# A change to a kernel

A Trainium2 kernel in raw Bass. Each change is traced through the code before it is run; then its result is given, and at the end why.

## The inputs

From the reference program:

~~~python
D_MODEL = 1024
BATCH = 1
SEQ = 256
DEPTH = 2
CHUNK = 64
Q_BLOCK = 128
N_A_LAYERS = DEPTH // 2
N_B_LAYERS = DEPTH - N_A_LAYERS
CONV_WIDTH = 31
D_FF = 4 * D_MODEL
N_HEADS = 8
QK_NOPE_DIM = 128
QK_ROPE_DIM = 64
QK_HEAD_DIM = QK_NOPE_DIM + QK_ROPE_DIM
V_HEAD_DIM = 128
Q_LORA_RANK = 384
KV_LORA_RANK = 256
ROPE_BASE = 10000.0
RMS_EPS = 1e-6
LN_EPS = 1e-5
HEAD_DIM = 64
ROPE_DIM = HEAD_DIM // 4
ROPE_THETA = 500000.0
N_FOX_HEADS = 8
N_DSA_HEADS = 8
N_MOBA_HEADS = D_MODEL // HEAD_DIM
DSA_KV_RANK = 128
DSA_NOPE_DIM = HEAD_DIM - ROPE_DIM
DSA_V_DIM = HEAD_DIM
N_IDX_HEADS = 4
IDX_DIM = 64
DSA_TOPK_MAX = 256
MOBA_BLOCK = 256
MOBA_TOPB_MAX = 3
D_FF_2 = 2816
CONV_WIDTH_2 = 3
MOBA_Q_CHUNK = 16
EPS = 1e-6
N_EVEN = (DEPTH + 1) // 2
N_ODD = DEPTH // 2
FOX_WIDTH = N_FOX_HEADS * HEAD_DIM
DSA_WIDTH = N_DSA_HEADS * HEAD_DIM
EVEN_IN_DIM = sum(EVEN_SIZES)
ODD_IN_DIM = 3 * N_MOBA_HEADS * HEAD_DIM
_drawn_inputs = setup_inputs
def setup_inputs(seed=0):
    out = dict(first_inputs(seed))
    for name, value in second_inputs(seed + 1).items():
        if name != "x":
            out[name + "_2"] = value
    return out
def setup_inputs(seed=0):
    import zlib
    import numpy as np
    out = dict(_drawn_inputs(seed))
    spreads = {}
    factors = {'conv_b_pw1': 2.865,
     'conv_ln_b': 2.749,
     'mla_q_norm_g': 3.315,
     'attn_norm_2': 8.0,
     'ffn_norm_2': 8.0,
     'final_norm_2': 2.91,
     'b_fox_f_2': 5.232,
     'g_ckv_2': 8.0,
     'w_uk_2': 2.951,
     'conv_b_2': 8.0}
    for name, (base, spread) in spreads.items():
        noise = np.random.default_rng([zlib.crc32(name.encode()), seed]).standard_normal(out[name].shape)
        drawn = base * np.exp(spread * noise) if base else spread * noise
        out[name] = __import__('jax').numpy.asarray(drawn.astype(out[name].dtype))
    for name, factor in factors.items():
        out[name] = (out[name] * factor).astype(out[name].dtype)
    return out
~~~

## The kernel

This version passes the check below. Parts that the changes do not touch are left out, as marked.

~~~python
from contextlib import ExitStack
import numpy as np
import concourse.bass as bass
from concourse import mybir
P = 128
D = 1024
T = 256
DC = D // P
TT = T // P
D_FF = 4096
FC = D_FF // P
D_FF2 = 2816
# ... lines 13 to 19 left out
U_RING = 4
# ... lines 21 to 84 left out
STREAM = [("pw1", 4), ("pw2", 2), ("ff1_0", 8), ("ff2_0", 8), ("kv", 1), ("dq", 1), ("ukv", 1), ("uq", 2),
          ("wo", 2), ("ff1_1", 8), ("ff2_1", 8), ("even", 6), ("oute", 2), ("up_0", 11), ("down_0", 8),
          ("odd", 6), ("outo", 2), ("up_1", 11), ("down_1", 8)]
FIRST = {}
UNITS = 0
for _name, _n in STREAM:
    FIRST[_name] = UNITS
# ... lines 92 to 199 left out
def conformer_mla_fox_dsa_moba_kernel(nc, w_stream, vec_dram, const_dram, x_dram, pos_dram, out_dram):
    with ExitStack() as ctx:
# ... lines 202 to 251 left out
        glu_parts = probs[:].rearrange("p b n -> p (b n)").bitcast(F16).rearrange("p (b h t) -> p b h t", b=U_RING, h=2)
# ... lines 253 to 288 left out
        u_shifted = [sem(f"u_shifted_{b}") for b in range(U_RING)]
        conv_product = sem("conv_product")
        u_written = [sem(f"u_written_{i}") for i in range(2)]
# ... lines 292 to 386 left out
                    if whole:
                        found.append((c, c % 2 if hd >= latent else (7, 3)[c % 2], hd))
            return found
        def length(kind):
            H, latent = KINDS[kind]["heads"], KINDS[kind]["latent"]
            return H + OUT_LAG + 1 + UP_LAG * (latent < H)
        ROPES = {"mla": [(kT, 8), (qT, 8), (qT, 9), (qT, 10), (qT, 11)],
                 "even": [(qT, c) for c in (8, 9, 10, 11, 4, 5, 6, 7)],
                 "odd": [(b, c) for c in range(8) for b in (qT, kT)]}
        ROPE_AT = {"mla": 0, "even": 5, "odd": 13}
        def swap_bank(name, at):
            return 4 + at % 2 if name == "mla" else 2
        o_in = (f_hi[:, 0:DC], f_lo[:, 0:DC])
        def even_place(n):
            return {0: (qT, 8), 1: (qT, 9), 2: (qT, 10), 3: (qT, 11), 4: (kT, 4), 5: (qT, 0), 6: (kT, 0), 7: (qT, 1),
                    8: (kT, 1), 9: (qT, 2), 12: (kT, 2), 13: (qT, 4), 14: (qT, 5), 15: (qT, 6), 18: (qT, 7), 19: (qT, 3),
                    20: (kT, 3)}.get(n)
        def even_bank(n):
            return n if n < 3 else (n - 3) % 2
        def glu_bank(j):
            return 2 * (j % 4)
        def conv_bank(c):
            return c % 7
        def hidden_bank(i, n):
            return n if isinstance(i, int) and i == 0 and n < RING + 2 else n % RING
        def wait_from(engine, semaphore, value):
            if not isinstance(value, int) or value > 0:
                engine.wait_ge(semaphore, value)
        block = ctx.enter_context(nc.Block())
        @block.sync
        def _(sp):
            gains, early = VCOL["taps"], CCOL["mla_mask"]
            def first_half(g, signal):
                at = slice(HALF * (g % 2), HALF * (g % 2) + HALF)
                sp.dma_start(staged[:, g // 2, at], w_stream[g // 2, :, at]).then_inc(signal, 16)
            sp.dma_start(vec[:, 0:gains], vec_dram[:, 0:gains]).then_inc(early_loaded, 16)
            first_half(0, landed_early[0])
            sp.dma_start(h[:], x_dram).then_inc(x_loaded, 16)
            first_half(1, landed[0])
            first_half(2, landed_early[1])
            first_half(3, landed[1])
            sp.wait_ge(early_loaded, 16)
            sp.dma_start(cst[:, 0:early], const_dram[:, 0:early]).then_inc(early_loaded, 16)
            sp.wait_ge(early_loaded, 32)
            sp.dma_start(vec[:, gains:], vec_dram[:, gains:]).then_inc(early_loaded, 16)
            def stream(first, end, columns):
                def unit(i, u):
                    sp.wait_ge(lo_split, i * 4 + (2 * u - 2))
                    sp.dma_start(staged[:, u % 2:u % 2 + 1, 0:columns],
                                 w_stream[bass.ds(i * 2 + u, 1), :, 0:columns].rearrange("u p n -> p u n")).then_inc(
                        landed[u % 2], 16)
                with sp.Fori(0, (end - first) // 2) as i:
                    unit(i, first)
                    unit(i, first + 1)
                if (end - first) % 2:
                    unit(0, end - 1)
            def write_glu(c):
                sp.wait_ge(u_lo_ready, c + 1)
# ... lines 445 to 451 stand in the diff
                for j in range(PACK):
                    sp.dma_start(shifted[c % U_RING].rearrange("p r h t -> p r (h t)")[CPART * j:CPART * j + CPART, :,
                                                                                       0:U_ROW - PACK],
                                 by_group[:, :, j:j + U_ROW - PACK]).then_inc(u_shifted[c % U_RING], 16)
            def early_unit(u):
                sp.wait_ge(lo_split, 2 * u - 2)
                sp.dma_start(staged[:, u % 2, :], w_stream[u]).then_inc(landed[u % 2], 16)
            early_unit(2)
            early_unit(3)
# ... lines 461 to 474 stand in the diff
            sp.dma_start(posi[:], pos_dram).then_inc(late_loaded, 16)
            at = 8
            for layer in range(2):
                down = FIRST[f"down_{layer}"]
                stream(at, down, UNIT)
                at = down + dict(STREAM)[f"down_{layer}"]
                stream(down, at, D_FF2)
            for c in range(DC):
                sp.wait_ge(out_written, c + 1)
                sp.dma_start(out_dram[:, c, :], xn[:, c, :]).then_inc(stored, 16)
            sp.wait_ge(stored, 16 * DC)
        @block.tensor
        def _(pe):
            def weights(s, o, n):
                return w_hi[:, s, o:o + n], w_lo[:, s, o:o + n]
            def features(out, s, o, kc, xh, xl, fresh=None, home=None):
                for c in range(kc):
                    if fresh:
                        fresh(c)
                    at = slice(o + P * c, o + P * c + P)
                    wh, wl = (home[0][:, at], home[1][:, at]) if home else weights(s, o + P * c, P)
                    pe.matmul(out, wh, xh[:, c, :], start=(c == 0), stop=False)
                    pe.matmul(out, wh, xl[:, c, :], start=False, stop=False)
                    last = pe.matmul(out, wl, xh[:, c, :], start=False, stop=(c == kc - 1))
                return last
            def part(name, s, first, end, kc, xh, xl, c):
                for j in range(first, end):
                    out = ps[:, j, 0:T]
                    wh, wl = weights(s, (j * kc + c) * P, P)
                    pe.matmul(out, wh, xh[:, c, :], start=(c == 0), stop=False)
                    pe.matmul(out, wh, xl[:, c, :], start=False, stop=False)
                    last = pe.matmul(out, wl, xh[:, c, :], start=False, stop=(c == kc - 1))
                    if c == kc - 1:
                        last.then_inc(product[name], 1)
            def together(name, n, xh, xl, fresh):
                arrived(2 * FIRST[name] + (n - 1) // 2)
                for c in range(DC):
                    fresh(c)
                    part(name, FIRST[name] % 2, 0, n, DC, xh, xl, c)
            def rows(out, s, o, n, kc, xh, xl, t, fresh=None):
                for c in range(kc):
                    if fresh:
                        fresh(c)
                    wh, wl = weights(s, o + n * c, n)
                    tok = slice(P * t, P * t + P)
                    pe.matmul(out, xh[:, c, tok], wh, start=(c == 0), stop=False)
                    pe.matmul(out, xh[:, c, tok], wl, start=False, stop=False)
                    last = pe.matmul(out, xl[:, c, tok], wh, start=False, stop=(c == kc - 1))
                return last
            def bank(name, n):
                if n >= RING:
                    pe.wait_ge(drained[name], n - RING + 1)
                return n % RING
            def arrived(g):
                pe.wait_ge(lo_split, g + 1)
            def normed(name):
                def fresh(c):
                    pe.wait_ge(x_lo_ready, SPLIT_AT[name] + c + 1)
# ... lines 533 to 613 left out
            def keep_warm(n, b=5):
                for _ in range(n):
                    pe.matmul(ps[:, b, 0:T], decay_k[:, 0:P], decay_k[:], start=True, stop=True)
# ... lines 617 to 670 left out
                            pe.wait_ge(s["o_lo"], z + c - 1)
                        o = ps[:, (7, 3)[c % 2], 0:T]
                        pT = probsT[:, hd % 2, :]
                        pe.matmul(o, spec["v"](hd, 0), pT[:, 0:T], start=True, stop=False)
                        pe.matmul(o[:, P:T], spec["v"](hd, 1), pT[:, T:SPAN], start=False, stop=True).then_inc(s["out"], 1)
            pe.wait_ge(dve_step, 1)
            keep_warm(12, 7)
            together("pw1", 2, x_hi, x_lo, normed("mix_pre_0"))
            def glu_chunk(j):
                u, s = FIRST["pw1"] + j // 2, (FIRST["pw1"] + j // 2) % 2
                def norm_sums(n):
                    def fresh(c):
                        if (n, c) == (3, 3):
                            pe.wait_ge(early_loaded, 32)
                            group_sums("mix_pre_0", 0)
                        if (n, c) == (4, 2):
                            group_sums("mix_pre_0", GROUPS)
                        if (n, c) == (4, 6):
                            sums("mix_pre_0")
                        if (n, c) == (5, 3):
                            spread_scale("mix_pre_0", inverted, NORM_AT["mix_pre_0"] + 1)
                    return fresh
                for e in range(2):
                    n = 2 * j + e
                    if e == 0:
                        arrived(2 * u + j % 2)
                    if j == 3:
                        pe.wait_ge(late_ready, 1)
                    if j >= 4:
                        pe.wait_ge(drained["pw1"], 2 * (j - 4) + 1 + e)
                    features(ps[:, glu_bank(j) + e, 0:T], s, n % 4 * DC * P, DC, x_hi, x_lo,
                             norm_sums(n)).then_inc(product["pw1"], 1)
            def conv_chunk(c):
                b = conv_bank(c)
                pe.wait_ge(u_shifted[c % U_RING], SHIFTED * (c // U_RING + 1))
                pe.wait_ge(pack_built, 2 * c + 2)
                if c < 7:
                    pe.wait_ge(drained["pw1"], 8 + c + 1)
                else:
                    pe.wait_ge(conv_ready, c - 6)
                u = shifted[c % U_RING]
                for q in range(PACKS):
                    at = slice(PACK * q, PACK * q + T)
                    for n, (w, h) in enumerate(((pack_hi, 0), (pack_hi, 1), (pack_lo, 0))):
                        for r in range(PACK):
                            last = pe.matmul(ps[CPART * r:CPART * r + CPART, b, 0:T], w[:, c, q, :, r], u[:, r, h, at],
                                             start=(q == 0 and n == 0), stop=(q == PACKS - 1 and n == 2))
                last.then_inc(conv_product, 1)
            def mean(c):
                pe.wait_ge(conv_ready, c + 1)
                last = pe.matmul(STAT, k("ones"), conv[:, c, :], start=(c == 0), stop=(c == DC - 1))
                if c == DC - 1:
                    last.then_inc(ln_summed, 1)
            for j in range(1, DC):
                glu_chunk(j)
            for c in range(DC):
                conv_chunk(c)
                if c == DC - 3:
# ... lines 729 to 734 stand in the diff
            last.then_inc(ln_summed, 1)
            spread_scale("layer_norm", ln_rooted, 2)
            keep_warm(4)
            together("pw2", 3, x_hi, x_lo, normed("layer_norm"))
            linear("pw2", 4, x_hi, x_lo, done=3)
            sums("mix_post_0")
            spread_scale("mix_post_0", inverted, NORM_AT["mix_post_0"] + 1)
            keep_warm(4)
            def mlp(layer):
                one, two = f"ff1_{layer}", f"ff2_{layer}"
                u0 = FIRST[one]
                def hidden_chunk(i, n, fresh=None):
                    s, j = n // 4, n % 4
                    if j % 2 == 0:
                        pe.wait_ge(lo_split, i * 4 + (2 * (u0 + s) + j // 2 + 1))
                    b = hidden_bank(i, n)
                    if b < RING:
                        wait_from(pe, drained[one], i * 8 + (n + 1 - RING))
                    features(ps[:, b, 0:T], (u0 + s) % 2, j * DC * P, DC, x_hi, x_lo, fresh).then_inc(product[one], 1)
                def norm_sums(n):
                    def fresh(c):
                        if (n, c) == (4, 4):
                            sums(f"ffn_pre_{layer}")
                        if (n, c) == (5, 1):
                            spread_scale(f"ffn_pre_{layer}", inverted, NORM_AT[f"ffn_pre_{layer}"] + 1)
                    return fresh
                together(one, RING, x_hi, x_lo, grouped(f"ffn_pre_{layer}"))
                group_sums(f"ffn_pre_{layer}", GROUPS)
                for n in range(RING, 8):
                    hidden_chunk(0, n, norm_sums(n))
                with pe.Fori(1, dict(STREAM)[one] // 2) as i:
                    for n in range(8):
                        hidden_chunk(i, n)
                pe.wait_ge(drained[one], FC - RING + 2)
                pe.sem_inc(drained[two], 2)
                u0 = FIRST[two]
                with pe.Fori(0, dict(STREAM)[two] // 2) as i:
                    for s in range(2):
                        pe.wait_ge(lo_split, i * 4 + (2 * (u0 + s) + 2))
                        pe.wait_ge(drained[two], i * 2 + (s + 1))
                        features(ps[:, s, 0:T], (u0 + s) % 2, 0, FC, f_hi, f_lo,
                                 None if s else hidden(f_lo_ready[layer], FC)).then_inc(product[two], 1)
                sums(f"ffn_post_{layer}")
                spread_scale(f"ffn_post_{layer}", inverted, NORM_AT[f"ffn_post_{layer}"] + 1)
                keep_warm(4)
            mlp(0)
            pe.wait_ge(late_loaded, 32)
            together("kv", 3, f_hi, f_lo, begun("mix_pre_1"))
            add_square("mix_pre_1", DC - 1)
            u = FIRST["dq"]
            for j in range(3):
                if j != 1:
                    arrived(2 * u + j // 2)
                features(ps[:, 4 + j, 0:T], u % 2, j * D, DC, x_hi, x_lo,
                         None if j else lambda c: pe.wait_ge(q_in_lo, c + 1)).then_inc(product["dq"], 1)
                if j == 0:
                    sums("kv_norm")
            u = FIRST["ukv"]
# ... lines 793 to 841 left out
            keep_warm(4)
# ... lines 843 to 1021 left out
            def glu_mlp(layer):
                up, down = f"up_{layer}", f"down_{layer}"
                u0, units = FIRST[up], dict(STREAM)[up]
                def unit(i, s):
                    for j in range(2):
# ... lines 1027 to 1031 left out
                        early_unit = isinstance(i, int) and i == 0 and s == 0
                        home, o = (EARLY[2 * u0 + j], 0) if early_unit else (None, 2 * j * DC * P)
# ... lines 1034 to 1138 left out
        def _(act):
# ... lines 1140 to 1144 left out
            def split(g):
                if g == 2:
                    act.wait_ge(landed_early[1], 16)
                if g in EARLY:
                    o = HALF * (g % 2)
                    act.wait_ge(landed[g // 2 % 2], 16 * (g // 4 + 1))
                    act.activation(EARLY[g][0], staged[:, g // 2 % 2, o:o + HALF], ACT.Copy, scale=SW).then_inc(hi_split, 1)
                elif g < HALVES:
                    hi(g, g // 2 % 2, 16 * (g // 4 + (g > 0)), USED.get(g, HALF))
# ... lines 1154 to 1191 left out
            def root_next():
                act.activation(unused[:], k("rms_eps"), ACT.Sqrt)
# ... lines 1194 to 1225 left out
                                                  accum_out=peak[:, b, 4 + t:5 + t])
                        last.then_inc(s["exp"], 1)
                    hd = i - TURN_LAG
                    if 0 <= hd < H:
                        act.wait_ge(s["turn"], z + hd + 1)
                        if hd >= 2:
                            act.wait_ge(s["out"], z + hd - 1)
                        act.activation(probsT[:, hd % 2, :], ps[:, (6, 2)[hd % 2], 0:SPAN], ACT.Copy).then_inc(
                            s["probsT"], 1)
                    for c, b, hd in ended(kind, i):
                        act.wait_ge(s["out"], z + hd + 1)
                        act.activation(x_hi[:, c, :], ps[:, b, 0:T], ACT.Copy, scale=SX).then_inc(s["o_hi"], 1)
                    for g, q in spread(kind, i, False):
                        quarter(g, q)
            def first_output(q):
                act.wait_ge((landed_early[0], landed[0])[q // 2], 16)
                at = slice(D * q, D * q + D)
                act.activation(w_hi[:, 0, at], staged[:, 0, at], ACT.Copy, scale=SW).then_inc((early_hi, hi_split)[q % 2], 1)
            def first_squares(chunks):
                for c in chunks:
                    act.activation(sq[:, c, :], h[:, c, :], ACT.Square).then_inc(squared, 1)
            act.wait_ge(dve_step, 1)
            act.activation(unused[:], decay_k[:, 0:1], ACT.Sqrt)
            first_output(0)
            first_output(1)
            act.wait_ge(tables_made, 1)
            act.wait_ge(x_loaded, 16)
            for c in range(DC):
                act.activation(x_hi[:, c, :], h[:, c, :], ACT.Copy, scale=v("mix_pre_0", c)).then_inc(x_hi_ready, 1)
            first_output(2)
            first_output(3)
            split(2)
            first_squares(range(GROUPS))
            split(3)
            first_squares(range(GROUPS, DC))
            copy_groups("mix_pre_0")
            root("mix_pre_0")
            act.activation(unused[:], k("rms_eps"), ACT.Sigmoid)
            split(4)
            def conv_out(c):
                act.wait_ge(conv_product, c + 1)
                act.activation(conv[:, c, :], ps[:, conv_bank(c), 0:T], ACT.Identity, bias=v("b_dw", c)).then_inc(
                    conv_ready, 1)
            u0 = FIRST["pw1"]
            act.wait_ge(tables_made, 2)
            for j in range(DC):
                act.wait_ge(drained["pw1"], 2 * j + 1)
                if j >= 2:
                    act.wait_ge(glu, j - 1)
                act.activation(m[:, 2 * (j % 2), :], tmp[:, j % 2, :], ACT.Sigmoid, bias=v("b_pw1", DC + j)).then_inc(
                    gate_ready, 1)
                act.wait_ge(glu, j + 1)
                if j >= U_RING:
                    act.wait_ge(u_written[j % 2], 16 * (j // 2 - 1))
                act.activation(glu_parts[:, j % U_RING, 0, TAPS - 1:TAPS - 1 + T], m[:, 2 * (j % 2) + 1, :], ACT.Copy,
                               scale=SX).then_inc(u_hi_ready, 1)
                if j < 3:
                    act.wait_ge(product["pw1"], 2 * j + 4)
# ... lines 1284 to 1294 stand in the diff
            act.wait_ge(ln_summed, 2)
            act.activation(root_col[:, 0:TT], ps[:, 4:4 + TT, 0], ACT.Sqrt, bias=k("ln_eps"), scale=1.0 / D).then_inc(ln_rooted, 1)
            for c in range(DC + 1):
                if c < DC:
                    act.wait_ge(ln_scaled, c + 1)
                    act.activation(xn[:, c, :], xn[:, c, :], ACT.Silu, bias=v("ln_b", c), scale=v("ln_g", c)).then_inc(
                        act_step, 1)
# ... lines 1302 to 1308 stand in the diff
            root("mix_post_0")
            last_behind("pw2")
            def mlp(layer):
                one, two = f"ff1_{layer}", f"ff2_{layer}"
                for c in range(DC):
                    begin(f"ffn_pre_{layer}", x_hi, h_ready[f"mix_{layer}"], 0, c)
                copy_groups(f"ffn_pre_{layer}")
                root(f"ffn_pre_{layer}")
                u0 = FIRST[one]
                act.wait_ge(product[one], 2)
                split(2 * u0 + 4)
                def hidden_chunk(i, n):
                    r = tmp[:, n % 2:n % 2 + 1, :]
                    if n % 2 == 1 and (n > 1 or not isinstance(i, int)):
                        act.wait_ge(product[one], i * 8 + (n + 1))
                        g = 2 * u0 + n // 2 + 4
                        hi(g, g // 2 % 2, i * 16 + 16 * (g // 4 + 1))
                    act.wait_ge(drained[one], i * 8 + (n + 1))
                    wait_from(act, f_lo_ready[layer], i * 8 + (n - 1))
                    act.activation(tmp[:, 2 + n % 2:3 + n % 2, :], r, ACT.Square)
                    act.activation(f_hi[:, bass.ds(i * 8 + n, 1), :], r, ACT.Square, scale=SF ** 0.5).then_inc(
                        f_hi_ready[layer], 1)
                for n in range(8):
                    hidden_chunk(0, n)
                with act.Fori(1, dict(STREAM)[one] // 2) as i:
                    for n in range(8):
                        hidden_chunk(i, n)
                if layer == 0:
                    act.wait_ge(tables_made, 6)
                    act.activation(tmp[:, 2, :], tmp[:, 0, :], ACT.Sin).then_inc(sines, 1)
                    act.activation(tmp[:, 3, :], tmp[:, 0, :], ACT.Sin, scale=0.5).then_inc(sines, 1)
                    root_next()
                u0, units = FIRST[two], dict(STREAM)[two]
                def unit(i, s):
                    act.wait_ge(product[two], i * 2 + (s + 1))
                    for e in range(2):
                        g = 2 * (u0 + s) + e + 4
                        hi(g, g // 2 % 2, i * 16 + 16 * (g // 4 + 1))
                with act.Fori(0, units // 2 - 1) as i:
                    unit(i, 0)
                    unit(i, 1)
                unit(units // 2 - 1, 0)
                square_last(two, f"ffn_post_{layer}", 1, INVF)
                root(f"ffn_post_{layer}")
            def last_halves(name, e):
                u = FIRST[name] + dict(STREAM)[name] - 1
                act.wait_ge(product[name], dict(STREAM)[name])
                split(2 * u + e + 4)
            mlp(0)
            last_halves("ff2_0", 0)
            for c in range(DC):
                begin("mix_pre_1", f_hi, h_ready["ffn_0"], 0, c)
            for c in range(DC):
                act.activation(x_hi[:, c, :], h[:, c, :], ACT.Copy, scale=v("mix_pre_1", c)).then_inc(q_in_hi, 1)
            root("mix_pre_1")
            last_halves("ff2_0", 1)
            u0 = FIRST["kv"]
            act.wait_ge(product["kv"], 2)
# ... lines 1367 to 1406 left out
            root_next()
# ... lines 1408 to 1508 left out
            root_next()
            behind("oute", "ffn2_0")
            def glu_mlp(layer, last_stage):
# ... lines 1512 to 1555 left out
                root_next()
# ... lines 1557 to 1615 left out
            root_next()
# ... lines 1617 to 1678 left out
        def _(dve):
# ... lines 1680 to 1691 left out
            def split(g):
                if g in EARLY:
                    o = HALF * (g % 2)
                    dve.wait_ge(hi_split, g + 1)
                    dve.scalar_tensor_tensor(EARLY[g][1], staged[:, g // 2 % 2, o:o + HALF], SW, EARLY[g][0], ALU.mult,
                                             ALU.subtract).then_inc(lo_split, 1)
                elif g < HALVES:
                    lo(g // 2 % 2, g % 2, g + 1, USED.get(g, HALF))
# ... lines 1700 to 1715 left out
                dve.wait_ge(x_hi_ready, SPLIT_AT[name] + c + 1)
                dve.scalar_tensor_tensor(dst[1][:, c, :], xn[:, c, :], SX, dst[0][:, c, :], ALU.mult,
                                         ALU.subtract).then_inc(x_lo_ready, 1)
            def scale_there(name):
                if name in BY_TOKEN:
                    dve.wait_ge(scale_spread, BY_TOKEN.index(name) + 1)
                    return SPREAD_SCALE
                dve.wait_ge(inverted, NORM_AT[name] + 1)
                return stat[:, 1, :]
            def copy_late(name):
                dve.tensor_copy(LATE_SCALE, scale_there(name)).then_inc(late_ready, 1)
            def scale(name, src, gain, dst, lag=1, meanwhile=None):
                n = NORM_CHUNKS[name]
                r = scale_there(name)
                for c in range(n + lag):
                    if c == lag and meanwhile:
                        meanwhile()
                    if c < n:
                        dve.scalar_tensor_tensor(xn[:, c, :], src[:, c, :], v(gain, c), r, ALU.mult,
                                                 ALU.mult).then_inc(scaled, 1)
                    if c >= lag:
                        x_lows(name, c - lag, dst)
            def post(name, ready, norm, dst):
                r = scale_there(name)
                base = DC * POSTS.index(name)
                for c in range(DC + 1):
                    if c < DC:
                        dve.scalar_tensor_tensor(m[:, c, :], m[:, c, :], v(name, c), r, ALU.mult,
                                                 ALU.mult).then_inc(m_scaled, 1)
                    if c:
                        low(norm, c - 1, dst)
                    if c < DC:
                        dve.wait_ge(m_scaled, base + c + 1)
                        dve.tensor_tensor(h[:, c, :], h[:, c, :], m[:, c, :], ALU.add).then_inc(h_ready[ready], 1)
            def evac(name, n, dst, scale=INV):
                dve.wait_ge(product[name], n + 1)
                dve.tensor_scalar(dst, ps[:, n % RING, 0:T], scale, None, ALU.mult).then_inc(drained[name], 1)
            def square(src, c):
                dve.tensor_tensor(sq[:, c:c + 1, :], src, src, ALU.mult).then_inc(m_squared, 1)
            def add_square(src, c, at, loop=None):
                i, per = loop or (0, 0)
                square(src, c)
                dve.wait_ge(m_squared, i * per + (at + 1))
                if at:
                    dve.wait_ge(m_added, i * per + at)
                dve.tensor_tensor(stat[:, 3:4, :], stat[:, 3:4, :], sq[:, c:c + 1, :], ALU.add).then_inc(m_added, 1)
            def into_m(name, norm):
                u0 = FIRST[name]
                chain(dve.memset(stat[:, 3, :], 0.0))
                for n in range(DC):
                    if n == DC - 1:
                        dve.wait_ge(last_squared, POSTS.index(norm) + 1)
                    if name == "pw2":
                        dve.wait_ge(product[name], n + 1)
                        dve.tensor_scalar(m[:, n, :], ps[:, n % RING, 0:T], INV, v("b_pw2", n), ALU.mult,
                                          ALU.add).then_inc(drained[name], 1)
                    else:
                        evac(name, n, m[:, n, :])
# ... lines 1774 to 1781 stand in the diff
            def into_h(name, norm):
                for n in range(DC):
                    dve.wait_ge(product[name], n + 1)
                    dve.scalar_tensor_tensor(h[:, n, :], ps[:, n % RING, 0:T], INV, h[:, n, :], ALU.mult,
                                             ALU.add).then_inc(h_ready[name], 1)
                    if n:
                        low(norm, n - 1, g_in)
                    if name == "outo" and n in (1, 3):
                        split(2 * FIRST[name] + n // 2 + 4)
                low(norm, DC - 1, g_in)
                if name == "oute":
                    split(2 * FIRST[name] + 5)
            def first_part(j):
                dve.wait_ge(part_product, j + 1)
                dve.scalar_tensor_tensor(h[:, j, :], ps[:, (j + 1) % 2, 0:T], INV, h[:, j, :], ALU.mult, ALU.add).then_inc(
                    part_added, 1)
            def late_tables(r):
                step(dve.tensor_tensor(tmp[:, 0, :], cos2[:], r, ALU.mult))
                chain(dve.tensor_tensor(tmp[:, 1, :], sin2[:], r, ALU.mult))
            def rope(name, i):
                c_tab, s_tab = (k("cos"), k("sin")) if name == "mla" else (tmp[:, 0, :], tmp[:, 1, :])
                b, c = ROPES[name][i]
                at = ROPE_AT[name] + i
                dve.wait_ge(swapped, at + 1)
                t = tmp[:, 2 + at % 2, :]
                step(dve.tensor_tensor(t, ps[:, swap_bank(name, at), 0:T], s_tab, ALU.mult))
                chain(dve.tensor_tensor(b[:, c, :], b[:, c, :], c_tab, ALU.mult))
                dve.tensor_tensor(b[:, c, :], b[:, c, :], t, ALU.add).then_inc(turned, 1)
            def quarter(g, q):
                o = HALF * (g % 2) + QUARTER * q
                dve.wait_ge(hi_split, g + 1)
                at = (slice(None), g // 2 % 2, slice(o, o + QUARTER))
                ins = dve.scalar_tensor_tensor(w_lo[at], staged[at], SW, w_hi[at], ALU.mult, ALU.subtract)
                if q == 3:
                    ins.then_inc(lo_split, 1)
            def attention(kind):
                spec, s, z = KINDS[kind], A[kind], EARLIER[kind]
                H = spec["heads"]
                for i in range(length(kind)):
                    if i < H:
                        b = i % 2
                        dve.wait_ge(s["scores"], z + i + 1)
                        if i >= 2:
                            dve.wait_ge(s["exp"], z + i - 1)
                        for t in range(TT):
                            sl = slice(P * t, P * t + P * (t + 1))
                            last = step(dve.tensor_tensor_reduce(scores[:, b, sl], ps[:, 4 + b, sl], spec["mask"](i)[:, sl],
                                                                 spec["scale"], TAKEN, ALU.add, ALU.max,
                                                                 peak[:, b, t:t + 1]))
                        dve.wait_ge(dve_step, last)
                        dve.tensor_scalar(peak[:, b, 2:4], peak[:, b, 0:2], -1.0, None, ALU.mult).then_inc(s["peak"], 1)
                    hd = i - 1
                    if 0 <= hd < H:
                        b = hd % 2
                        dve.wait_ge(s["exp"], z + hd + 1)
                        if hd >= 2:
                            dve.wait_ge(s["norm"], z + hd - 1)
                        dve.reciprocal(peak[:, b, 6:8], peak[:, b, 4:6]).then_inc(s["inv"], 1)
# ... lines 1840 to 1862 left out
                chain(dve.tensor_tensor(cos2[:], tmp[:, 3, :], tmp[:, 3, :], ALU.mult))
                chain(dve.tensor_scalar(cos2[:], cos2[:], -2.0, 1.0, ALU.mult, ALU.add))
            step(dve.memset(decay_k[:], 0.0))
            dve.memset(pad[:], 0.0)
            dve.memset(logf_rows[:], 0.0)
            dve.wait_ge(early_loaded, 16)
            at = slice(VCOL[SCALED_GAINS[0]], VCOL[SCALED_GAINS[-1]] + DC)
            dve.tensor_scalar(vec[:, at], vec[:, at], SX, None, ALU.mult).then_inc(tables_made, 1)
            dve.memset(probs[:], 0.0)
            def first_output(q):
                dve.wait_ge((early_hi, hi_split)[q % 2], q // 2 + 1)
                at = slice(D * q, D * q + D)
                ins = dve.scalar_tensor_tensor(w_lo[:, 0, at], staged[:, 0, at], SW, w_hi[:, 0, at], ALU.mult, ALU.subtract)
                if q % 2:
                    ins.then_inc(lo_split, 1)
            first_output(0)
            first_output(1)
            dve.wait_ge(tables_made, 1)
            for c in range(DC):
                low("mix_pre_0", c, (x_hi, x_lo))
            first_output(2)
            first_output(3)
            at = slice(VCOL["b_dw"], VCOL["b_dw"] + DC)
            dve.tensor_scalar(vec[:, at], vec[:, at], 1.0 / INV, None, ALU.mult).then_inc(tables_made, 1)
            split(2)
            split(3)
            dve.wait_ge(early_loaded, 48)
            dve.tensor_copy(copies16, k("copies")).then_inc(tables_made, 1)
            dve.tensor_scalar(taps_hi, v("taps", 0, TAP_COLS), SW, None, ALU.mult).then_inc(tables_made, 1)
            dve.wait_ge(tables_made, 4)
            dve.scalar_tensor_tensor(taps_lo, v("taps", 0, TAP_COLS), SW, taps_hi, ALU.mult, ALU.subtract).then_inc(tables_made, 1)
            invert("mix_pre_0")
            copy_late("mix_pre_0")
            def late_pair(j):
                for e in range(2):
                    dve.wait_ge(product["pw1"], 2 * j + 1 + e)
                    dve.tensor_tensor(tmp[:, 2 * e + j % 2, :], ps[:, glu_bank(j) + e, 0:T], LATE_SCALE, ALU.mult).then_inc(
                        drained["pw1"], 1)
            def pack(c, e):
                taps, packed = ((taps_hi, pack_hi), (taps_lo, pack_lo))[e]
                w = taps[:, PACKS * PACK * c:PACKS * PACK * (c + 1)].rearrange("p (q r) -> p q r", q=PACKS)
                dve.tensor_tensor(packed[:, c, :, :, :], w.unsqueeze(2).to_broadcast([P, PACKS, CPART, PACK]),
                                  copies16.rearrange("p (m r) -> p m r", r=PACK).unsqueeze(1).to_broadcast(
                                      [P, PACKS, CPART, PACK]), ALU.mult).then_inc(pack_built, 1)
            u0 = FIRST["pw1"]
            dve.wait_ge(late_ready, 1)
            dve.wait_ge(tables_made, 5)
            for j in range(DC):
                late_pair(j)
                pack(j, 0)
                dve.wait_ge(drained["pw1"], 2 * j + 2)
                dve.wait_ge(gate_ready, j + 1)
                dve.scalar_tensor_tensor(m[:, 2 * (j % 2) + 1, :], tmp[:, 2 + j % 2, :], v("b_pw1", j),
                                         m[:, 2 * (j % 2), :], ALU.add, ALU.mult).then_inc(glu, 1)
                pack(j, 1)
                dve.wait_ge(u_hi_ready, j + 1)
                dve.scalar_tensor_tensor(glu_parts[:, j % U_RING, 1, TAPS - 1:TAPS - 1 + T], m[:, 2 * (j % 2) + 1, :],
                                         SX, glu_parts[:, j % U_RING, 0, TAPS - 1:TAPS - 1 + T], ALU.mult,
# ... lines 1921 to 1934 stand in the diff
            scale_there("layer_norm")
            for c in range(DC + 3):
                if c < DC:
                    dve.tensor_tensor(conv[:, c, :], conv[:, c, :], SPREAD_SCALE, ALU.mult).then_inc(ln_scaled, 1)
                if c >= 3:
                    x_lows("layer_norm", c - 3, (x_hi, x_lo))
            into_m("pw2", "mix_post_0")
            invert("mix_post_0")
            dve.wait_ge(tables_made, 1)
            post("mix_post_0", "mix_0", "ffn_pre_0", (x_hi, x_lo))
            def mlp(layer):
                one, two = f"ff1_{layer}", f"ff2_{layer}"
                u0 = FIRST[one]
                split(2 * u0 + 2)
                split(2 * u0 + 3)
                invert(f"ffn_pre_{layer}")
                copy_late(f"ffn_pre_{layer}")
                dve.wait_ge(late_ready, LATE_COPIED.index(f"ffn_pre_{layer}") + 1)
                def hidden_low(i, n):
                    f = tmp[:, 2 + n % 2:3 + n % 2, :]
                    dve.wait_ge(f_hi_ready[layer], i * 8 + (n + 1))
                    at = bass.ds(i * 8 + n, 1)
                    dve.scalar_tensor_tensor(f_lo[:, at, :], f, SF, f_hi[:, at, :], ALU.mult, ALU.subtract).then_inc(
                        f_lo_ready[layer], 1)
                def hidden_chunk(i, n):
                    dve.wait_ge(product[one], i * 8 + (n + 1))
                    wait_from(dve, f_hi_ready[layer], i * 8 + (n - 1))
                    dve.scalar_tensor_tensor(tmp[:, n % 2, :], ps[:, hidden_bank(i, n), 0:T], 0.0, LATE_SCALE, ALU.max,
                                             ALU.mult).then_inc(drained[one], 1)
                    if n or not isinstance(i, int):
                        hidden_low(i, n - 1)
                    if n % 2 == 0 and (n or not isinstance(i, int)):
                        g = 2 * u0 + n // 2 + 3
                        lo(g // 2 % 2, g % 2, i * 4 + (g + 1))
                for n in range(8):
                    hidden_chunk(0, n)
                with dve.Fori(1, dict(STREAM)[one] // 2) as i:
                    for n in range(8):
                        hidden_chunk(i, n)
                hidden_low(0, FC - 1)
                split(2 * FIRST[two] + 3)
                if layer == 0:
                    angles()
                u0 = FIRST[two]
                chain(dve.memset(stat[:, 3, :], 0.0))
                def unit(i, s, end=False):
                    if end:
                        dve.wait_ge(last_squared, POSTS.index(f"ffn_post_{layer}") + 1)
                    dve.wait_ge(product[two], i * 2 + (s + 1))
                    mc = m[:, bass.ds(i * 2 + s, 1), :]
                    dve.tensor_scalar(mc, ps[:, s:s + 1, 0:T], INVF, None, ALU.mult).then_inc(drained[two], 1)
                    dve.wait_ge(drained[two], i * 2 + (s + 3))
                    if end:
                        return
                    add_square(mc, s, ADDED_AT[f"ffn_post_{layer}"] + s, (i, 2))
                    for e in range(2):
                        g = 2 * (u0 + s) + e + 4
                        lo(g // 2 % 2, e, i * 4 + (g + 1))
# ... lines 1993 to 2285 left out
def stream_of(a):
# ... lines 2287 to 2300 left out
    fill("pw2", columns(a["conv_w_pw2"][0]), 4)
# ... lines 2302 to 2389 left out
~~~

## The check

Each version is built for the chip and then run in the instruction-level simulator with its race detector on. The run must end, and the outputs must be finite and agree with the reference within bounds. A version can fail by a data race, a semaphore race, a deadlock, NaN or inf, wrong values, a read of memory that it has not written, or a refusal by the build. The simulator fills memory that was never written with NaN and refuses most reads of bytes that still belong to an earlier tile.

## Change 1, to the kernel above

~~~diff
--- before.py
+++ after.py
@@ -445,7 +445,7 @@
                 sp.dma_start(u_rows[c], glu_parts[:, c % U_RING, :, :].rearrange("p h t -> p (h t)")).then_inc(
                     u_written[c % 2], 16)
             def spread_glu(c):
-                sp.wait_ge(u_written[c % 2], 16 * (c // 2 + 1))
+                sp.wait_ge(u_written[c % 2], 16 * (c // 2 + 1) if c < U_RING else 16 * DC // 2)
                 if c >= U_RING:
                     sp.wait_ge(conv_product, c - U_RING + 1)
                 by_group = u_rows[c].rearrange("(r c) n -> c r n", r=PACK)
@@ -461,14 +461,13 @@
             for c in range(U_RING):
                 write_glu(c)
                 spread_glu(c)
-                if c == 1:
-                    early_unit(4)
+            early_unit(4)
             write_glu(U_RING)
+            early_unit(5)
+            for c in range(U_RING + 1, DC):
+                write_glu(c)
             for c in range(U_RING, DC):
-                if c + 1 < DC:
-                    write_glu(c + 1)
                 spread_glu(c)
-            early_unit(5)
             early_unit(6)
             early_unit(7)
             sp.dma_start(cst[:, early:], const_dram[:, early:]).then_inc(late_loaded, 16)
@@ -729,6 +728,7 @@
                     pe.wait_ge(drained["pw1"], 2 * DC)
                 for n in {DC - 3: (0, 1, 2), DC - 2: (3, 4), DC - 1: (5, 6, 7)}.get(c, ()):
                     mean(n)
+            keep_warm(8, 3)
             for c in range(DC):
                 pe.wait_ge(ln_squared, c + 1)
                 last = by_token(4, sq[:, c, :], c == 0, c == DC - 1)
@@ -1284,11 +1284,11 @@
                     split(2 * u0 + j + 5)
             act.wait_ge(product["pw1"], 2 * DC)
             for c in range(DC):
+                if c == DC - 2:
+                    root_next()
                 conv_out(c)
-                if c < 2:
+                if c < 4:
                     split(2 * FIRST["pw2"] + c)
-            split(2 * FIRST["pw2"] + 2)
-            root_next()
             for c in range(DC):
                 act.wait_ge(ln_centred, c + 1)
                 act.activation(sq[:, c, :], conv[:, c, :], ACT.Square).then_inc(ln_squared, 1)
@@ -1302,7 +1302,6 @@
                 if c:
                     act.wait_ge(act_step, c)
                     act.activation(x_hi[:, c - 1, :], xn[:, c - 1, :], ACT.Copy, scale=SX).then_inc(x_hi_ready, 1)
-            split(2 * FIRST["pw2"] + 3)
             behind("pw2")
             root_next()
             square_last("pw2", "mix_post_0", (DC - 1) % RING, INV, v("b_pw2", DC - 1))
@@ -1774,8 +1773,6 @@
                     if n < DC - 1:
                         dve.wait_ge(drained[name], n + 1)
                         add_square(m[:, n:n + 1, :], n % 2, ADDED_AT[norm] + n)
-                    if name == "pw2" and n == 0:
-                        split(2 * u0 + 3)
                     if n % 2 and n < DC // 2:
                         split(2 * u0 + n // 2 + 4)
                 dve.wait_ge(drained[name], DC)
@@ -1921,14 +1918,13 @@
                                          ALU.subtract).then_inc(u_lo_ready, 1)
                 if j < 4:
                     split(2 * u0 + j + 4)
-            for g in range(2):
+            for g in range(4):
                 split(2 * FIRST["pw2"] + g)
             dve.wait_ge(ln_summed, 1)
             dve.wait_ge(conv_ready, DC)
             for c in range(DC):
                 dve.scalar_tensor_tensor(conv[:, c, :], STAT, -1.0 / D, conv[:, c, :], ALU.mult, ALU.add).then_inc(
                     ln_centred, 1)
-            split(2 * FIRST["pw2"] + 2)
             dve.wait_ge(ln_rooted, 1)
             dve.reciprocal(root_col[:, TT:2 * TT], root_col[:, 0:TT]).then_inc(ln_rooted, 1)
             dve.wait_ge(ln_centred, DC)
~~~

### Trace

1. Hunks in order.
 - `spread_glu`: the wait on `u_written[c % 2]` for c = 4..7 becomes `16 * DC // 2`; c = 0..3 keep `16 * (c // 2 + 1)`.
 - SP body: `early_unit(4)` (`staged` slot 0, `landed[0]`) moves from after spread 1 to after spread 3. `early_unit(5)` (`staged` slot 1, `landed[1]`) moves to just after `write_glu(4)`. Writes 5, 6, 7 now all precede spreads 4..7.
 - PE: `keep_warm(8, 3)`, eight matmuls into PSUM bank 3, after the conv loop.
 - ACT: `root_next()` moves before `conv_out(6)`; halves 8..11 are split after `conv_out(0..3)`.
 - ACT: the later split of half 11 is removed.
 - DVE `into_m`: the split of half 11 at n = 0 is removed.
 - DVE: halves 8..11 are split in one run before the `ln_summed` wait, and the later split of half 10 is removed.

2. Values for `u_written`. Writes 0, 2, 4, 6 add 16 each to `u_written[0]`; writes 1, 3, 5, 7 to `u_written[1]`. `16 * DC // 2` is 128 // 2 = 64, so spread 4 waits for writes 0, 2, 4 and 6. The Trainium skill warns that two DMAs in flight on one semaphore can satisfy an intermediate count with parts of each. Writes 4 and 6 can now be in flight together; would any wait ask for 48? Spreads ask for 16 or 32 (c < 4) and 64 (c ≥ 4). ACT asks for `16 * (j // 2 - 1)`: 16, 16, 32, 32 for j = 4..7. None asks for 48, and 64 is the full total, so it identifies all four writes.

3. Can ACT's 32 be met by a wrong write? For j = 6, `u_written[0]` ≥ 32 stands for writes 0 and 2. Write 4 is issued after spread 2, which itself waits for 32 on that semaphore, so write 4 adds nothing below 32. Likewise write 5 follows spread 3, which waits for 32 on `u_written[1]`. Write 2 follows spread 0's wait for 16, write 3 follows spread 1's. Every intermediate value has one meaning.

4. Reuse of `glu_parts`. Slot j % 4 is rewritten by ACT at j ≥ 4 after write j − 4: j = 4 needs 16 (write 0), j = 7 needs 32 (writes 1, 3). DVE writes the other half of the slot after `u_hi_ready` j + 1, which lies behind that wait. Nothing moved there. `u_rows[c]` is a separate row per c, so writes 5..7 running ahead of spread 4 overwrite nothing.

5. Does moving the writes ahead of the spreads close a cycle? SP at write 7 needs `u_lo_ready` 8, thus DVE j = 7. That needs `product["pw1"]`, and PE issues all `glu_chunk(j)` before `conv_chunk(0)`. ACT j = 7 needs write 3 only. No spread ≥ 4 is needed by any of these. Then spread 4 needs `conv_product` 1, and `conv_chunk(0)` needs spread 0, `pack_built` 2 and `drained["pw1"]` 9. Spread 7 needs `conv_product` 4, from chunks 0..3, which use spreads 0..3. `conv_chunk(7)` needs `conv_ready` 1. The order terminates.

6. `shifted` slots: spread 4 overwrites slot 0 after `conv_product` 1, spread 7 slot 3 after 4. Those lines are unchanged, and `u_shifted` is refilled only after PE has passed its wait on the first fill.

7. Early units. `early_unit(4)` waits for `lo_split` 6. DVE gives 2 from `first_output`, then halves 2, 3, then 4..7 after j = 0..3; 6 arrives at j = 1. `early_unit(5)` waits for 8, reached at j = 3. It stands after `write_glu(4)`, which needs DVE j = 4, so the count is already there. At 8 both passes over unit 3 in `staged` slot 1 are done, so unit 5 lands on free bytes. `early_unit(6)` and `early_unit(7)` wait for 10 and 12, from halves 8..11.

8. Do ACT's splits wait for the right load? `hi(g, ..., 16 * (g // 4 + (g > 0)))` gives 48 for g = 8..11. `landed[0]` gets 16 from `first_half(1)`, 16 from unit 2, 16 from unit 4: 48. `landed[1]` gets `first_half(3)`, unit 3, unit 5: 48. Units 6 and 7 are issued after `lo_split` 10 and 12, behind the splits of 8..11, so they cannot fill those counts.

9. Does writing halves 10 and 11 into `w_hi` slot 1 during the conv overwrite live weights? Slot 1 held unit 3, pw1's last unit. `act.wait_ge(product["pw1"], 2 * DC)` stands before the conv loop, so PE has finished reading. DVE's `lo` waits for `hi_split` g + 1, which ACT raises after the same wait. The conv reads `pack_hi`, `pack_lo` and `shifted`. Their allocation is left out; `pack(j)` fills the pack arrays from j = 0 while pw1 weights are live in both slots.

10. Are halves 8..11 split once each, in order? ACT: c = 0..3 give 8, 9, 10, 11. DVE: `range(4)` gives 8..11. The three removed DVE or ACT tails were exactly 10 and 11. `into_m` goes on with 12 at n = 1 and 13 at n = 3. `hi_split` and `lo_split` keep one value per half. The body of `behind` is left out, but it comes after half 11 both before and after.

11. Cycle through the new splits? DVE waits at half 11 for `hi_split` 12, behind `conv_out(3)`. That needs `conv_chunk(3)`, with spread 3 and `drained["pw1"]` 12. DVE has finished its glu loop by then, so all of `drained` and `pack_built` are raised. ACT's half 10 needs unit 5, which step 7 shows issued early. PE's `mean` needs `conv_ready` only. No circle.

12. `keep_warm(8, 3)`: could ACT still be reading bank 3? Conv chunk 3 used it (3 % 7), read by `conv_out(3)`. Before the new line, `mean(7)` has `pe.wait_ge(conv_ready, 8)`, so every conv read is complete. The glu reads of bank 3 are behind `drained["pw1"]`.

13. Could bank 3 hold `STAT`, which DVE reads for `ln_centred` at about this time? Its definition is left out. The printed code constrains it: `mean(0)` runs after `conv_chunk(5)` with only `conv_ready` 1 awaited, while `conv_out(3)` may still read bank 3. `STAT` there would already be a PSUM collision. The conv uses banks 0..6 and `mean` is preceded by `drained["pw1"]` 16, which is the drain of `glu_bank(7) + 1`, bank 7. That points to bank 7. The following `by_token(4, ...)` results are read from banks 4 and 5. Later pw2 matmuls into bank 3 come from PE itself, and the skill has matmuls complete in program order.

14. Operands: `decay_k` is zeroed under `dve_step` 1, which PE awaited. `root_next` at c = 6 reads `k("rms_eps")` and writes only `unused`; it follows every Sigmoid, and the later `root_col` Sqrt is still before the Silu loop. `conv_out` uses Identity and splits use Copy, both filler functions in every set by the skill's account.

15. Weighing: no fault is found. The riskiest access is the overlap of writes 4 and 6 (and 5 and 7) on one semaphore, closed by the wait for 64. Next is bank 3, closed by `mean(7)`'s wait for `conv_ready` 8, with the unseen placement of `STAT` as the remaining doubt. The forecast is a pass.

Verdict before the run: it passes the check (chance of passing: 90 in 100).

### Result

The version passed the check. It also gave the right result on a Trainium2 chip.

## Why change 1 passed

A near version failed with a semaphore race:

~~~text
SemaphoreRace: SP (I-107) waits for semaphore $124 u_written_0 >= 48, which can be met by SP (I-97) (incremented it to 48) and also by SP (I-103) (incremented it to 64): on hardware the wait may pass after either.
~~~

From that version to this one:

~~~diff
--- before.py
+++ after.py
@@ -446,5 +446,5 @@
                     u_written[c % 2], 16)
             def spread_glu(c):
-                sp.wait_ge(u_written[c % 2], 16 * (c // 2 + 1))
+                sp.wait_ge(u_written[c % 2], 16 * (c // 2 + 1) if c < U_RING else 16 * DC // 2)
                 if c >= U_RING:
                     sp.wait_ge(conv_product, c - U_RING + 1)
~~~

The weak point is `u_written`, which two DMAs in flight now share. Writes 5, 6 and 7 are issued before `spread_glu(4)`, so writes 4 and 6 can both be raising `u_written[0]`, and writes 5 and 7 `u_written[1]`.

The near version differs only in the wait, which was `sp.wait_ge(u_written[c % 2], 16 * (c // 2 + 1))`. For c = 4 that is 48. The message reports a wait for `u_written_0 >= 48` that I-97 (to 48) or I-103 (to 64) can meet; these are likely writes 4 and 6, and I-107 the wait of spread 4. Spread 5 would ask 48 of `u_written[1]` in the same way (not run).

The DMA page of the Trainium skill gives the reason: each DMA engine posts its own increment, so part of write 6 can fill the count while part of `u_rows[4]` is still missing.

`16 * (c // 2 + 1) if c < U_RING else 16 * DC // 2` asks 64 for c = 4 to 7. That is the sum of all four writes on one semaphore, so only their full completion meets it. For c below 4 the old values are sound, because each `spread_glu` waits for its write before the next write on that semaphore is issued. ACT asks only 16 and 32, and both are already settled when write 4 or 5 is issued.

The trace in hindsight. The forecast was right. Steps 2 and 3 decided it: they found the shared semaphore, showed that no wait asks for 48, and showed why 64, 16 and 32 each have one meaning. The near run confirms that 48 was the danger. Step 3's closing "Every intermediate value has one meaning" is too wide: it holds for 16 and 32, but 48 can be reached through write 4 or write 6, as the message shows.

Step 10 is false in "The three removed DVE or ACT tails": four splits were removed, ACT's of halves 10 and 11 and DVE's of halves 10 and 11. The conclusion of one split per half on each engine holds.

Step 13 guessed bank 7 for `STAT`, whose definition is left out. The pass shows no reported bank conflict with the `keep_warm` on bank 3, but does not print the bank. Steps 9 and 10 also leaned on unprinted parts, the allocation of the pack arrays and the body of `behind`.

To carry over. When DMA issues are moved so that two of them on one semaphore can be in flight together, check every wait on it for a value between totals: here, with writes 4 and 6 overlapping, 48 names no finished state, and 64, the sum of all issued writes, does.
